# A change to a kernel

A Trainium2 kernel in raw Bass. Each change is traced through the code before it is run; then its result is given, and at the end why.

## The inputs

From the reference program:

~~~python
D_MODEL = 1024
BATCH = 1
SEQ = 512
DEPTH = 1
D_MIX = D_MODEL
ATTN_HEAD_DIM = 64
ATTN_HEADS = (D_MIX // 2) // ATTN_HEAD_DIM
ATTN_KV_HEADS = 2
ATTN_WIDTH = ATTN_HEADS * ATTN_HEAD_DIM
ATTN_KV_WIDTH = ATTN_KV_HEADS * ATTN_HEAD_DIM
WINDOW = 128
BLOCK = 128
ROPE_THETA = 10000.0
GLA_HEADS = 4
GLA_WIDTH = D_MIX - ATTN_WIDTH
GLA_DV = GLA_WIDTH // GLA_HEADS
GLA_DK = GLA_DV // 2
GLA_QK_WIDTH = GLA_HEADS * GLA_DK
GLA_GATE_RANK = 16
GLA_GATE_TAU = 16.0
GLA_CHUNK = 64
D_FF = 2816
PLE_DIM = 256
EPS = 1e-6
IN_SIZES = (ATTN_WIDTH, ATTN_KV_WIDTH, ATTN_KV_WIDTH,
            GLA_QK_WIDTH, GLA_QK_WIDTH, GLA_WIDTH, GLA_GATE_RANK, GLA_WIDTH)
D_IN = sum(IN_SIZES)
DEPTH_2 = 2
MEM_LEN = 256
BLOCK_Q = 128
CONV_W = 3
CONV_CH = D_MODEL // 2
DIFF_HEADS = 4
DIFF_HEAD_DIM = 64
DIFF_V_DIM = 2 * DIFF_HEAD_DIM
DIFF_QK = DIFF_HEADS * 2 * DIFF_HEAD_DIM
DIFF_WIDTH = DIFF_HEADS * DIFF_V_DIM
EVEN_IN = 3 * CONV_CH + 2 * DIFF_QK + DIFF_WIDTH
SB_HEADS = 16
def setup_inputs(seed=0):
    out = dict(first_inputs(seed))
    for name, value in second_inputs(seed + 1).items():
        if name != "x":
            out[name + "_2"] = value
    return out
def setup_inputs(seed=0):
    import zlib
    import numpy as np
    out = dict(_drawn_inputs(seed))
    spreads = {}
    factors = {'q_norm': 8.0,
     'k_norm': 7.386,
     'attn_sinks': 8.0,
     'ple_gate_norm': 4.704,
     'norm_xattn_2': 8.0,
     'norm_mem_2': 8.0,
     'norm_ffn_2': 3.997,
     'even_q_gain_2': 7.149,
     'even_k_gain_2': 7.4,
     'even_subln_2': 6.174,
     'x_q_gain_2': 8.0,
     'x_k_gain_2': 8.0}
    for name, (base, spread) in spreads.items():
        noise = np.random.default_rng([zlib.crc32(name.encode()), seed]).standard_normal(out[name].shape)
        drawn = base * np.exp(spread * noise) if base else spread * noise
        out[name] = __import__('jax').numpy.asarray(drawn.astype(out[name].dtype))
    for name, factor in factors.items():
        out[name] = (out[name] * factor).astype(out[name].dtype)
    return out
~~~

## The kernel

This version passes the check below. Parts that the changes do not touch are left out, as marked.

~~~python
from contextlib import ExitStack
import concourse.bass as bass
import numpy as np
from concourse import mybir
P = 128
SEQ = 512
D = 1024
KT = D // P
DFF = 2816
FT = DFF // P
EPS = 1e-6
NEG = -1e30
TILES = 16
SLAB = TILES * P
NB = SEQ // P
MEM = 256
# ... lines 17 to 20 left out
AX = mybir.AxisListType.X
GROUPS = [8, 8, 6]
DOWN = KT // 2
MLP_SLABS = sum(GROUPS) + DOWN * len(GROUPS)
MIX1_SLABS = 10
MIX1_FIRST = 6
# ... lines 27 to 31 left out
AT_MIX1 = AT_MLP1 + MLP_SLABS
# ... lines 33 to 46 left out
LAM0 = 0.8 - 0.6
SLIDE_ITEMS = [(t, b) for t in range(4) for b in range(NB)]
DIFF_ITEMS = [(h, b) for h in range(4) for b in range(NB)]
CROSS_ITEMS = [(h, half) for h in range(4) for half in range(2)]
# ... lines 51 to 63 left out
LEVELS = 7
def spread_quarters(steps):
    at, ends, i = {}, {}, 0
    for c, n in enumerate(steps):
        for q in range(4):
            at.setdefault(i + q * n // 4, []).append(4 * c + q)
        i += n
        ends[i - 1] = c
    return at, ends
def cut_at(t, kb):
    return [9 * P, 6 * P, 2 * P * (1 + t % 2), P * (t % 2)][kb]
# ... lines 75 to 82 stand in the diff
        out[name] = at
# ... lines 84 to 94 left out
    def done(self, sem):
        k = sem.name
        self.n[k] = self.n.get(k, 0) + 1
        self.eng.wait_ge(sem, self.i * self.per.get(k, 0) + self.n[k])
# ... lines 99 to 106 left out
def build(nc, wstream, gains, conv_w, lam_in, base, rope, later, gla_masks, alibi, gate_up,
          x_in, p_in, mem_in, out):
    ctx = ExitStack()
    with ctx:
        def sb(name, shape, dt=FP32, scope=ctx):
            return scope.enter_context(nc.sbuf_tensor(name, shape, dt))
# ... lines 113 to 124 left out
        w_lo = sb("w_lo", [P, 4, SLAB], FP32R)
# ... lines 126 to 132 stand in the diff
        rs_mem = sb("rs_mem", [P, MEM])
        rs_col = sb("rs_col", [P, 8])
        sums = sb("sums", [P, SEQ])
        ident_r = sb("ident_r", [P, P], FP32R)
        neg_sinks = sb("neg_sinks", [P, 8])
        tmp = sb("tmp", [P, SEQ])
        def gcol(name, k=0, n=1):
            return g_sb[:, GAIN[name] + k:GAIN[name] + k + n]
# ... lines 141 to 150 left out
        with ExitStack() as s:
            m1_gq = sb("m1_gq", [P, 2, SEQ], FP32, s)
            m1_gk = sb("m1_gk", [P, 2, SEQ], FP32, s)
            m1_gv = sb("m1_gv", [P, NB, SEQ], FP32, s)
            m1_gog = sb("m1_gog", [P, 4, SEQ], FP32, s)
            m1_b = sb("m1_b", [P, 2, SEQ], FP32, s)
            m1_q = sb("m1_q", [P, 4, SEQ], FP32, s)
# ... lines 158 to 169 stand in the diff
                gl_mask = sb("gl_mask", [P, (MASKED - 1) * P // 4], FP32, t)
                gl_state = sb("gl_state", [P, NB - 1, 2, P], FP32, t)
# ... lines 172 to 178 left out
        with ExitStack() as s:
            ev_y = sb("ev_y", [P, 4, SEQ], FP32, s)
            ev_q = sb("ev_q", [P, 4, SEQ], FP32, s)
# ... lines 182 to 188 stand in the diff
        with ExitStack() as s:
            cr_q = sb("cr_q", [P, KT, SEQ], FP32, s)
            cr_k = sb("cr_k", [P, KT, MEM], FP32, s)
# ... lines 192 to 196 left out
            cr_s = sb("cr_s", [P, 2, 2, MEM], FP32, s)
# ... lines 198 to 205 left out
        ps = ctx.enter_context(nc.psum_tensor("ps", [P, 8, SEQ], FP32))
# ... lines 207 to 215 left out
        acc_free = sem("acc_free")
# ... lines 217 to 237 left out
        v_step = sem("v_step")
# ... lines 239 to 242 left out
        p_ready = sem("p_ready")
        pt_ready = sem("pt_ready")
        pt_copied = sem("pt_copied")
# ... lines 246 to 252 left out
        z_ready = sem("z_ready")
        soft_ready = sem("soft_ready")
# ... lines 255 to 273 left out
        lam_exps = sem("lam_exps")
# ... lines 275 to 373 left out
        def _(pe):
# ... lines 375 to 495 left out
            def eighth_features(c, e):
                if e == 0:
                    start_slab(c)
                j = e // 4
                for k in range(2 * (e % 4), 2 * (e % 4) + 2):
                    w = slice((j * KT + k) * P, (j * KT + k + 1) * P)
                    mm_(acc(c, j), w_hi[:, c % 4, w], op_hi[:, k, :], start=(k == 0), stop=False)
                    mm_(acc(c, j), w_hi[:, c % 4, w], op_lo[:, k, :], start=False, stop=False)
                    mm = mm_(acc(c, j), w_lo[:, c % 4, w], op_hi[:, k, :], start=False, stop=(k == KT - 1))
                if e == 7:
                    mm.then_inc(slab_done, 1)
            def eighth_positions(c, e):
                if e == 0:
                    start_slab(c)
                r = e // 2
                wh = w_hi[:, c % 4, :].rearrange("p (k n) -> p k n", k=KT)
                wl = w_lo[:, c % 4, :].rearrange("p (k n) -> p k n", k=KT)
                o = acc_rows(c)[:, r, :]
                for k in range(KT // 2 * (e % 2), KT // 2 * (e % 2 + 1)):
                    xh, xl = op_hi[:, k, r * P:(r + 1) * P], op_lo[:, k, r * P:(r + 1) * P]
                    mm_(o, xh, wh[:, k, :], start=(k == 0), stop=False)
                    mm_(o, xl, wh[:, k, :], start=False, stop=False)
                    mm = mm_(o, xh, wl[:, k, :], start=False, stop=(k == KT - 1))
                if e == 7:
                    mm.then_inc(slab_done, 1)
# ... lines 521 to 528 stand in the diff
                        parts = score_parts(i, *items[i])
                        for o, l, r, _ in parts:
                            mm_(o, l, r, start=True, stop=False, skip_group_check=True)
                        for o, _, _, bias in parts:
# ... lines 533 to 548 stand in the diff
                pe.wait_ge(rs_used, job + 1)
# ... lines 550 to 571 left out
            rotate(m1_k[:], job + 4)
            pe.wait_ge(aux["gup"], 16)
            pe.wait_ge(acc_free, c + 2 + 3)
            pe.wait_ge(rot_read, 4)
# ... lines 576 to 582 stand in the diff
            def slide_scores(i, t, b):
                lo = max(b - 1, 0) * P
                w = (b + 1) * P - lo
# ... lines 586 to 594 stand in the diff
                    pe.wait_ge(slide_copied, t)
                for a in range(w):
                    for j in range(2):
                        mm = mm_(ps[64 * j:64 * j + 64, 3, b * P:(b + 1) * P],
                                 m1_v[:, b - w + 1 + a, 64 * j:64 * j + 64],
                                 m1_pt[:, it % 2, (j * w + a) * P:(j * w + a + 1) * P],
# ... lines 601 to 606 stand in the diff
                      slide_between)
            pe.wait_ge(slide_copied, 4)
            pe.wait_ge(e_ready, n["it"])
            def gl_products(l, beside):
                q, k = (m1_gq, m1_gk) if l == 0 else (gl_q, gl_k)
                if l > 0:
                    pe.wait_ge(gl_qk_ready, l)
                for bp in range(2):
                    if 0 < l <= MASKED:
                        pe.wait_ge(gl_a_ready, 2 * (l - 1) + bp + 1)
                    elif l > MASKED:
                        pe.wait_ge(gl_c_ready, 2 * (l - 1 - MASKED) + bp + 1)
                    elif bp:
                        pe.wait_ge(gl_s_ready, NB - 1)
                    for b in range(2):
                        for t in range(2):
                            for j in range(2):
                                o = (2 * b + t) * P
                                at = slice((2 * bp + b) * P, (2 * bp + b + 1) * P)
# ... lines 626 to 633 stand in the diff
            for t in range(2):
# ... lines 635 to 641 stand in the diff
                    for j in range(2):
                        h = 2 * t + j
                        mm = mm_(ps[64 * j:64 * j + 64, 6 + t, b * P:(b + 1) * P],
# ... lines 645 to 654 stand in the diff
                    for j in range(2):
# ... lines 656 to 659 left out
            for bp in range(2):
                pe.wait_ge(gl_c_ready, 2 * (LEVELS - MASKED) + bp + 1)
# ... lines 662 to 728 left out
            def diff_scores(i, h, b):
                w = (b + 1) * P
# ... lines 731 to 737 stand in the diff
                for a in range(b + 1):
# ... lines 739 to 747 left out
            def cross(at, layer):
# ... lines 749 to 803 left out
                i0, N = n["it"], len(CROSS_ITEMS)
# ... lines 805 to 913 left out
        def _(act):
            done = Signals(act).done
            n = {"sq": 0, "job": 0, "tile": 0, "it": 0, "h": 0, "conv": 0, "summed": 0, "xsq": 0, "norm": 0,
                 "used": 0}
            f_ = nc.scalar.activation
            def high(c, off=0, half=0):
                if c >= SLABS:
                    return
                act.wait_ge(w_landed[c % 2], 16 * half + 16 * (c // 2))
                if c >= 4:
                    act.wait_ge(slab_done, off + (c - 3))
                elif c == 3:
                    act.wait_ge(slab_done, off + 1)
                f_(w_hi[:, c % 4, :], w_raw[:, c % 2, :], ACT.Copy).then_inc(w_hi_ready, 1)
            def logs_and_exps():
                nc.scalar.preload_act_table_set("natural_log_exp_and_others")
            def load(name, dst, src):
                act.dma_start(dst, src).then_inc(aux[name], 16)
# ... lines 932 to 993 left out
            def inverse_rms_x(row=rs_x, columns=rs_col[:, 0:NB]):
# ... lines 995 to 999 left out
                for dst, src in pairs:
                    f_(dst, src, ACT.Ln, bias=gcol("eps"), scale=1.0 / D).then_inc(a_step, 1)
# ... lines 1002 to 1005 left out
            def mlp(at, conv=False):
# ... lines 1007 to 1009 left out
                def finish_up(c, f, i):
                    if conv:
                        act.wait_ge(scaled_ready, 8 * i + (n["h"] + f + 1))
                        act.wait_ge(h_ready, 8 * i + (n["h"] + f))
                        for j in range(2):
# ... lines 1015 to 1017 left out
                            f_(conv_buf[:, j, :], u_buf[:, j, :], ACT.Copy, scale=tap).then_inc(tap_ready, 1)
                        act.wait_ge(conv_ready, 8 * i + (n["conv"] + f + 1))
                        f_(sil[:, c % 2, :], conv_buf[:, 0, :], ACT.Silu).then_inc(sil_ready, 1)
                    else:
                        act.wait_ge(scaled_ready, 8 * i + (n["h"] + f + 1))
                        f_(sil[:, c % 2, :], sil[:, c % 2, :], ACT.Silu).then_inc(sil_ready, 1)
# ... lines 1024 to 1035 left out
                    up(at + 24 + f, 16 + f, 0)
                down(at + 24 + GROUPS[2], 0, DOWN - 1)
# ... lines 1038 to 1048 stand in the diff
                        ins = f_(stat[:, st + 6 + j:st + 7 + j], gcol("sinks", sinks + j), ACT.Exp,
                                 bias=stat[:, st + 2 + j:st + 3 + j])
                ins.then_inc(e_ready, 1)
            def copy_turned(it, pt, width, banks):
                act.wait_ge(pt_ready, it + 1)
                if it - n["it"] >= 2:
                    act.wait_ge(pv_ready, it - 1)
                f_(pt[:, it % 2, 0:width], ps[:, banks[it % len(banks)], 0:width], ACT.Copy
# ... lines 1057 to 1071 stand in the diff
                f_(piece_of_slab(w_hi[:, c, :], q), piece_of_slab(w_raw[:, c, :], q), ACT.Copy
                   ).then_inc(piece_hi_ready if q < PIECES - 1 else w_hi_ready, 1)
            logs_and_exps()
            for q in range(PIECES):
# ... lines 1076 to 1079 left out
                for k in range(2 * q, 2 * q + 2):
                    f_(op_hi[:, k, :], x[:, k, :], ACT.Copy, scale=gcol("ffn1", k)).then_inc(op_hi_ready, 1)
# ... lines 1082 to 1087 left out
            f_(ident_r[:], ident, ACT.Copy).then_inc(ident_ready, 1)
# ... lines 1089 to 1097 left out
            f_(m1_band[:], m1_c[:, 2 * SEQ + P:M1C], ACT.Copy).then_inc(band_ready, 1)
# ... lines 1099 to 1114 left out
            f_(sp, m1_la[:].rearrange("p a n -> p (a n)"), ACT.Abs).then_inc(a_step, 1)
            done(a_step)
            f_(sp, sp, ACT.Exp, scale=-1.0).then_inc(a_step, 1)
            done(a_step)
            f_(sp, sp, ACT.Ln, bias=1.0).then_inc(soft_ready, 1)
# ... lines 1120 to 1126 left out
            def to_end():
                act.wait_ge(gl_e_ready, 1)
                for t in range(2):
                    for b in range(NB):
                        at = slice(b * P, (b + 1) * P)
                        ins = f_(m1_la[:, t, at], m1_b[:, t, at], ACT.Exp, scale=-1.0,
                                 bias=m1_b[:, t, (b + 1) * P - 1:(b + 1) * P])
                ins.then_inc(gl_x_ready, 1)
            def level_exp(l):
                act.wait_ge(gl_e_ready, l + 1)
                f_(m1_la[:], m1_la[:], ACT.Exp).then_inc(gl_x_ready, 1)
# ... lines 1138 to 1142 left out
            for t in range(2):
                f_(sq[:, t, 0:(NB - 1) * P], ps[:, 4 + t, 0:(NB - 1) * P], ACT.Copy).then_inc(gl_kn_ready, 1)
            def gl_cornered(l):
                half = 1 << (l - 1)
                for bp in range(2):
                    act.wait_ge(gl_p_ready, 2 * l + bp + 1)
                    if l == MASKED:
                        act.wait_ge(gl_a_ready, 2 * (MASKED - 1) + bp + 1)
                    for j in range(0, P, 2 * half):
                        ins = f_(gl_a[j:j + half, bp, :, j + half:j + 2 * half],
                                 gl_raw(bp)[j:j + half, :, j + half:j + 2 * half], ACT.Copy)
# ... lines 1154 to 1167 stand in the diff
                if h < 3:
# ... lines 1169 to 1187 left out
            def gate(d):
                for j in range(2):
                    act.wait_ge(gate_scaled, 2 * d + j + 1)
                    f_(pl_g[:, j, :], pl_g[:, j, :], ACT.Sigmoid).then_inc(gated, 1)
            for d in range(DOWN - 1):
                high(AT_PLE + 1 + d + 3)
# ... lines 1194 to 1200 stand in the diff
            inverse_rms_x()
            act.wait_ge(aux["bias"], 16)
            for h in range(4):
                ins = f_(ev_bias[:, h, :], ev_s[:, h // 2, h % 2, :], ACT.Copy)
            ins.then_inc(bias_ready, 1)
            for d in range(1, 5):
                high(c + d + 3)
                for t in range(2 * d - 2, 2 * d):
                    square_made(ev_q[:, t, :] if t < 4 else ev_k[:, t - 4, :], c + d - 1)
                for t in range(2):
# ... lines 1211 to 1217 stand in the diff
                      lambda it, i: copy_turned(it, ev_pt, (DIFF_ITEMS[i][1] + 1) * P, [0]),
                      c + EVEN_FIRST, DIFF_ENDS)
            square_made(ev_q[:, 0, :])
# ... lines 1221 to 1226 left out
            def cross(at, layer):
# ... lines 1228 to 1249 left out
                inverse_rms(2 * P, MEM, 2, keys_bank(at))
                high(at + 9)
                i0, N = n["it"], len(CROSS_ITEMS)
                for i in range(N + 1):
# ... lines 1254 to 1260 stand in the diff
                                     accum_out=stat[:, st + 4 + j:st + 5 + j])
                        ins.then_inc(e_ready, 1)
                        if i in CROSS_SUMS:
                            inverse_rms(2 * P, MEM, 2, 2 - keys_bank(at) if CROSS_SUMS[i][1] else keys_bank(at))
# ... lines 1265 to 1285 left out
            f_(od_later[:], od_mask[:], ACT.Copy).then_inc(later_ready, 1)
# ... lines 1287 to 1290 left out
            def soft(t, kb):
                at, w = cut_at(t, kb), SEQ - kb * P
                buf = od_s[:, :, at:at + w]
                act.wait_ge(z_done, NB * t + NB - kb)
                f_(buf, z_of(t, kb), ACT.Exp).then_inc(a_step, 1)
                done(a_step)
                f_(buf, buf, ACT.Ln, bias=1.0).then_inc(sp_ready, 1)
            def weights(t, kb):
                at, w = weight_at(t, kb), SEQ - kb * P
                act.wait_ge(arg_ready, NB * t + NB - kb)
# ... lines 1301 to 1321 left out
        def _(dve):
# ... lines 1323 to 1335 left out
            def apply(dst, src, gain, cols=SEQ, last=True):
                dve.wait_ge(rs_ready, n["job"] + 1)
                ins = v.scalar_tensor_tensor(dst, src, gain, rs[:, n["job"] % 2, 0:cols], ALU.mult, ALU.mult)
                if last:
                    ins.then_inc(rs_used, 1)
                    done(rs_used)
                    n["job"] += 1
                else:
                    ins.then_inc(v_step, 1)
                    done(v_step)
# ... lines 1346 to 1352 left out
            def add_squares(k, cols=SEQ):
                src = sq[:, n["xsq"] % 2, 0:cols]
# ... lines 1355 to 1399 left out
            def keep(c, dsts, scale=None):
                dve.wait_ge(slab_done, c + 1)
                for j, dst in enumerate(dsts):
                    rows = dst.shape[0]
                    if scale is None:
                        ins = v.tensor_tensor(dst, acc(c, j)[0:rows, :], rs_x[0:rows, :], ALU.mult)
                    else:
                        ins = v.scalar_tensor_tensor(dst, acc(c, j), scale, rs_x[:], ALU.mult, ALU.mult)
                    if j == len(dsts) - 1:
                        ins.then_inc(acc_free, 1)
                        done(acc_free)
                    else:
                        ins.then_inc(v_step, 1)
                        done(v_step)
# ... lines 1414 to 1443 left out
            def mlp(at, name, conv=False, scale=0.5, also=None):
                def up(c, f, i):
                    dve.wait_ge(slab_done, 12 * i + (c + 1))
                    if conv:
# ... lines 1448 to 1451 left out
                        for j in range(2):
# ... lines 1453 to 1459 left out
                            v.scalar_tensor_tensor(buf[:, 2:SEQ], u[:, 0:SEQ - 2], w0, buf[:, 2:SEQ],
                                                   ALU.mult, ALU.add).then_inc(v_step if j else conv_ready, 1)
                            done(v_step if j else conv_ready)
                        value = conv_buf[:, 1, :]
                    else:
                        v.tensor_tensor(sil[:, c % 2, :], acc(c, 0), rs_x[:], ALU.mult).then_inc(scaled_ready, 1)
                        done(scaled_ready)
                        v.tensor_tensor(tmp[:], acc(c, 1), rs_x[:], ALU.mult).then_inc(acc_free, 1)
# ... lines 1468 to 1470 left out
                    v.tensor_tensor(tmp[:], sil[:, c % 2, :], value, ALU.mult).then_inc(v_step, 1)
                    done(v_step)
                    slot = f % 8
                    v.tensor_copy(h_hi[:, slot, :], tmp[:]).then_inc(v_step, 1)
                    done(v_step)
                    v.tensor_tensor(h_lo[:, slot, :], tmp[:], h_hi[:, slot, :].bitcast(FP32),
                                    ALU.subtract).then_inc(h_ready, 1)
# ... lines 1478 to 1499 left out
                n["taps"] += 2 * FT if conv else 0
# ... lines 1501 to 1507 stand in the diff
                if sinks is None:
                    v.tensor_scalar(negm, mx, -0.125, None, ALU.mult).then_inc(m_ready, 1)
                else:
# ... lines 1511 to 1526 stand in the diff
                    v.tensor_scalar(b, b, r[:, 1:2], None, ALU.mult).then_inc(p_ready, 1)
                    done(p_ready)
                else:
                    v.tensor_scalar(r[:, 1:2], r[:, 1:2], lam, None, ALU.mult).then_inc(v_step, 1)
                    done(v_step)
                    v.tensor_scalar(a, a, r[:, 0:1], None, ALU.mult).then_inc(v_step, 1)
                    done(v_step)
                    v.scalar_tensor_tensor(a, b, r[:, 1:2], a, ALU.mult, ALU.add).then_inc(p_ready, 1)
# ... lines 1535 to 1555 stand in the diff
                    dve.wait_ge(piece_hi_ready, (PIECES - 1) * c + q + 1)
# ... lines 1557 to 1574 left out
            def rotated(tile):
                dve.wait_ge(rot_ready, n["rot"] + 1)
                v.tensor_tensor(tmp[:], ps[:, 5 + n["rot"] % 2, :], sin, ALU.mult).then_inc(rot_read, 1)
# ... lines 1578 to 1582 left out
                v.tensor_tensor(tile, tile, tmp[:], ALU.add).then_inc(v_step, 1)
                done(v_step)
            keep(c, [m1_q[:, 0, :], m1_q[:, 1, :]])
# ... lines 1586 to 1592 stand in the diff
            for t in range(2, 4):
                head_norm([m1_q[:, t, :]], [gcol("q")])
            dve.wait_ge(slab_done, c + 4)
            v.tensor_tensor(m1_v[:], acc_rows(c + 3)[:, :, 0:P], rs_rows(NB, P), ALU.mult).then_inc(v_step, 1)
# ... lines 1597 to 1604 left out
            rotated(m1_k[:])
            dve.wait_ge(gate_ready, 1)
            for t in range(2):
                v.tensor_scalar(m1_la[:, t, :], ps[:, 6 + t, :], gcol("gate_b", t), None,
# ... lines 1609 to 1627 stand in the diff
                if k == 0:
# ... lines 1629 to 1631 left out
            def slide_out(it, i):
                t, b = SLIDE_ITEMS[i]
                if b == NB - 1:
                    dve.wait_ge(pv_ready, it + 1)
                    v.tensor_copy(m1_q[:, t, :], ps[:, 3, :]).then_inc(slide_copied, 1)
# ... lines 1637 to 1642 stand in the diff
                done(gl_e_ready)
            def gl_decays(l):
# ... lines 1645 to 1648 left out
                v.tensor_tensor(ee[:, :, 0:half], mid, bb[:, :, 0:half], ALU.subtract).then_inc(v_step, 1)
                done(v_step)
                v.tensor_tensor(ee[:, :, half:size], bb[:, :, half:size], mid, ALU.subtract).then_inc(gl_e_ready, 1)
                done(gl_e_ready)
            def from_end():
                dve.wait_ge(gl_x_ready, 2)
                v.tensor_tensor(k_to_end(), m1_gk[:], m1_la[:], ALU.mult).then_inc(gl_kend_ready, 1)
                done(gl_kend_ready)
                gl_decays(1)
# ... lines 1658 to 1664 stand in the diff
                a, b = (0, size) if l == 1 else (half, half)
# ... lines 1666 to 1674 left out
            def gl_masked(l):
                for bp in range(2):
                    dve.wait_ge(gl_p_ready, 2 * l + bp + 1)
                    if l == 0:
                        ins = v.tensor_tensor(gl_a[:, bp, :, :], gl_raw(bp), spread(ident, 8), ALU.mult)
                    else:
                        ins = v.copy_predicated(gl_a[:, bp, :, :], spread(level_mask(l), 8), gl_raw(bp))
                    ins.then_inc(gl_a_ready, 1)
                    done(gl_a_ready)
# ... lines 1684 to 1702 left out
            gl_masked(0)
# ... lines 1704 to 1710 stand in the diff
                    keep(c + 9, [m1_gog[:, 2, :], m1_gog[:, 3, :]])
# ... lines 1712 to 1716 left out
            for h in range(4):
                apply(tmp[:], ps[:, h, :], gcol("gla_out"))
                v.tensor_tensor(tmp[:], tmp[:], m1_gog[:, h, :], ALU.mult).then_inc(v_step, 1)
# ... lines 1720 to 1768 left out
            def convolve(d):
# ... lines 1770 to 1773 left out
                v.tensor_tensor(ev_c[:, 1, :], acc(c + d, 1), rs_x[:], ALU.mult).then_inc(acc_free, 1)
                done(acc_free)
                v.tensor_tensor(ev_c[:, 1, :], ev_c[:, 0, :], ev_c[:, 1, :], ALU.mult).then_inc(v_step, 1)
# ... lines 1777 to 1781 left out
                for back in (1, 2):
                    v.scalar_tensor_tensor(y[:, back:SEQ], u[:, 0:SEQ - back], tap[2 - back],
                                           y[:, back:SEQ], ALU.mult, ALU.add).then_inc(v_step, 1)
# ... lines 1785 to 1800 left out
            for d in range(5):
# ... lines 1802 to 1805 left out
                if d:
                    for t in range(2 * d - 2, 2 * d):
                        head_norm([heads[t]], [gcol("eq" if t < 4 else "ek")])
            keep_rows(c + 5, ev_v[:, :, 256:512])
            dve.wait_ge(aux["lam"], 16)
            pairs = ev_lam[:].rearrange("p (a b) n -> p a b n", b=2)
# ... lines 1812 to 1827 stand in the diff
                    convolve(k)
                else:
                    out_gate(k - 4)
            def diff_out(it, i):
                h, b = DIFF_ITEMS[i]
                if b == NB - 1:
                    dve.wait_ge(pv_ready, it + 1)
                    v.tensor_copy(ev_q[:, h, :], ps[:, 1, :]).then_inc(tile_ready, 1)
                    done(tile_ready)
            attention(len(DIFF_ITEMS),
                      lambda it, i: maxima(it, (DIFF_ITEMS[i][1] + 1) * P),
                      lambda it, i: probabilities(it, ev_s, (DIFF_ITEMS[i][1] + 1) * P, lam=neg_lam),
                      diff_out, diff_between, DIFF_ENDS)
            for t in range(4):
# ... lines 1842 to 1848 stand in the diff
                use_rs_x()
# ... lines 1850 to 1863 left out
                def keep_values(h):
                    c = at + VALUE_SLABS[h]
                    dve.wait_ge(slab_done, c + 1)
                    v.tensor_tensor(cr_v[:, :, h * 256:(h + 1) * 256],
                                    ps[:, 2 - keys_bank(at), :].rearrange("p (a n) -> p a n", a=2),
                                    rs_rows(2, 256, NB), ALU.mult).then_inc(acc_free, 1)
# ... lines 1870 to 1873 left out
                def add_pair(h):
# ... lines 1875 to 1877 left out
                    v.tensor_tensor(a, a, b, ALU.add).then_inc(sq_added, 1)
# ... lines 1879 to 1892 left out
                i0, N = n["it"], len(CROSS_ITEMS)
# ... lines 1894 to 1900 stand in the diff
                        v.tensor_reduce(stat[:, st:st + 2], ps[:, 4 + i % 2, :].rearrange("p (a n) -> p a n", a=2),
                                        AX, ALU.max).then_inc(v_step, 1)
                        done(v_step)
                        v.tensor_scalar(stat[:, st + 2:st + 4], stat[:, st:st + 2], -(2 * P) ** -0.5, None,
# ... lines 1905 to 1911 stand in the diff
                        for d in range(2):
# ... lines 1913 to 1934 left out
            def softplus(t, kb):
# ... lines 1936 to 1944 left out
                v.tensor_tensor(od_lo[:, :, at:at + w], buf, hi.bitcast(FP32), ALU.subtract).then_inc(softplus_cut, 1)
# ... lines 1946 to 2004 left out
def _shape_constants():
# ... lines 2006 to 2025 left out
    alibi = np.concatenate([np.where(dist >= 0, -8 * s * dist, NEG) for s in slopes], axis=1).astype(f)
    return base, rope, later, gla, alibi
def lay_out(i):
# ... lines 2029 to 2035 left out
    slabs = _mlp(i["ffn1_w_gate"][0], i["ffn1_w_up"][0], i["ffn1_w_down"][0])
# ... lines 2037 to 2065 left out
    bp = _by_partition
# ... lines 2067 to 2086 left out
    base, rope, later, gla, alibi = _shape_constants()
# ... lines 2088 to 2110 left out
~~~

## The check

Each version is built for the chip and then run in the instruction-level simulator with its race detector on. The run must end, and the outputs must be finite and agree with the reference within bounds. A version can fail by a data race, a semaphore race, a deadlock, NaN or inf, wrong values, a read of memory that it has not written, or a refusal by the build. The simulator fills memory that was never written with NaN and refuses most reads of bytes that still belong to an earlier tile.

## Change 1, to the kernel above

~~~diff
--- before.py
+++ after.py
@@ -75,8 +75,8 @@
 def weight_at(t, kb):
     return [7 * P, 4 * P, 2 * P, P * (t % 2)][kb]
 SLIDE_ENDS = {7: 0, 15: 1}
-MASKED = 6
-DIFF_QUARTERS, DIFF_ENDS = spread_quarters([3, 2, 3, 2, 3, 2])
+MASKED = 5
+DIFF_QUARTERS, DIFF_ENDS = spread_quarters([3, 3, 3, 3, 3, 2])
 def column_map(sizes):
     at, out = 0, {}
     for name, n in sizes:
@@ -126,7 +126,7 @@
         cbase = sb("cbase", [P, 3, P])
         ident, ones, halves = cbase[:, 0, :], cbase[:, 1, :], cbase[:, 2, :]
         g_sb = sb("g_sb", [P, GAINS])
-        stat = sb("stat", [P, 32])
+        stat = sb("stat", [P, 40])
         sq = sb("sq", [P, 2, SEQ])
         rs = sb("rs", [P, 2, SEQ])
         rs_x = sb("rs_x", [P, SEQ])
@@ -158,12 +158,11 @@
             m1_la = sb("m1_la", [P, 2, SEQ], FP32, s)
             gl_end = sb("gl_end", [P, 2, NB], FP32, s)
             with ExitStack() as t:
-                m1_glr = sb("m1_glr", [16, SEQ], FP32, t)
                 m1_gup = sb("m1_gup", [16, 2, P], FP32, t)
                 m1_k = sb("m1_k", [P, SEQ], FP32, t)
                 m1_v = sb("m1_v", [P, NB, P], FP32, t)
                 m1_band = sb("m1_band", [P, 2 * P], FP32R, t)
-                m1_s = sb("m1_s", [P, 2, 2, 2 * P], FP32, t)
+                m1_s = sb("m1_s", [P, 3, 2, 2 * P], FP32, t)
                 m1_pt = sb("m1_pt", [P, 2, 4 * P], FP32, t)
                 m1_c = sb("m1_c", [P, M1C], FP32, t)
             with ExitStack() as t:
@@ -182,7 +181,7 @@
             ev_k = sb("ev_k", [P, 4, SEQ], FP32, s)
             ev_v = sb("ev_v", [P, NB, SEQ], FP32, s)
             ev_c = sb("ev_c", [P, 2, SEQ], FP32, s)
-            ev_s = sb("ev_s", [P, 2, 2, SEQ], FP32, s)
+            ev_s = sb("ev_s", [P, 3, 2, SEQ], FP32, s)
             ev_pt = sb("ev_pt", [P, 2, SEQ], FP32, s)
             ev_bias = sb("ev_bias", [P, 4, SEQ], FP32R, s)
             ev_lam = sb("ev_lam", [P, 4, 64], FP32, s)
@@ -521,8 +520,7 @@
             def attention(slabs, items, score_parts, p_blocks, outputs, turn_banks, between):
                 i0, N, T = n["it"], len(items), len(turn_banks)
                 pe.wait_ge(rs_used, n["job"])
-                pe.wait_ge(acc_free, slabs + 2)
-                for i in range(N + 2):
+                for i in range(N + 3):
                     if i < N:
                         if i >= 2:
                             pe.wait_ge(e_ready, i0 + i - 1)
@@ -533,16 +531,18 @@
                             mm = mm_(o, ident_r[:], bias, start=False, stop=True, skip_group_check=True)
                         mm.then_inc(s_ready, 1)
                     between(i)
-                    if 1 <= i <= N:
-                        pe.wait_ge(p_ready, i0 + i)
-                        if i - 1 >= T:
-                            pe.wait_ge(pt_copied, i0 + i - T)
-                        for b, src in enumerate(p_blocks(i0 + i - 1, *items[i - 1])):
-                            mm = nc.tensor.transpose(ps[:, turn_banks[(i - 1) % T], b * P:(b + 1) * P], src, ident)
+                    if 2 <= i <= N + 1:
+                        pe.wait_ge(p_ready, i0 + i - 1)
+                        if i == 2:
+                            pe.wait_ge(acc_free, slabs + 2)
+                        if i - 2 >= T:
+                            pe.wait_ge(pt_copied, i0 + i - 1 - T)
+                        for b, src in enumerate(p_blocks(i0 + i - 2, *items[i - 2])):
+                            mm = nc.tensor.transpose(ps[:, turn_banks[(i - 2) % T], b * P:(b + 1) * P], src, ident)
                         mm.then_inc(pt_ready, 1)
-                    if i >= 2:
-                        pe.wait_ge(pt_copied, i0 + i - 1)
-                        outputs(i0 + i - 2, *items[i - 2])
+                    if i >= 3:
+                        pe.wait_ge(pt_copied, i0 + i - 2)
+                        outputs(i0 + i - 3, *items[i - 3])
                 n["it"] += N
             mlp(AT_MLP1)
             def rotate(tile, job):
@@ -576,7 +576,7 @@
             for t in range(2):
                 if t:
                     pe.wait_ge(rs_ready, n["job"])
-                mm = mm_(ps[:, 6 + t, :], m1_gup[:, t, :], m1_glr[:], start=True, stop=True)
+                mm = mm_(ps[:, 6 + t, :], m1_gup[:, t, :], sums[0:16, :], start=True, stop=True)
             mm.then_inc(gate_ready, 1)
             to_features(c + 5)
             n["op"] += KT
@@ -586,9 +586,12 @@
                 return [(ps[:, 4 + 2 * (i % 2) + j, 0:w], m1_q[64 * j:64 * j + 64, t, b * P:(b + 1) * P],
                          m1_k[64 * j:64 * j + 64, lo:(b + 1) * P], m1_band[:, 2 * P - w:2 * P]) for j in range(2)]
             def slide_between(i):
-                (eighth_positions if i < 16 else eighth_features)(AT_MIX1 + MIX1_FIRST + i // 8, i % 8)
+                if i < len(SLIDE_ITEMS):
+                    eighth_positions(AT_MIX1 + MIX1_FIRST + i // 8, i % 8)
+                else:
+                    eighth_features(AT_MIX1 + MIX1_FIRST + i // 8, i % 8)
             def slide_blocks(it, t, b):
-                return [m1_s[:, it % 2, j, a * P:(a + 1) * P] for j in range(2) for a in range(2 if b else 1)]
+                return [m1_s[:, it % 3, j, a * P:(a + 1) * P] for j in range(2) for a in range(2 if b else 1)]
             def slide_out(it, t, b):
                 w = 2 if b else 1
                 if b == 0 and t >= 1:
@@ -601,6 +604,7 @@
                                  start=(a == 0), stop=(a == w - 1))
                 mm.then_inc(pv_ready, 1)
             pe.wait_ge(rot_read, n["rot"])
+            pe.wait_ge(z_ready, 1)
             pe.wait_ge(ident_ready, 1)
             pe.wait_ge(band_ready, 1)
             attention(AT_MIX1 + MIX1_FIRST, SLIDE_ITEMS, slide_scores, slide_blocks, slide_out, [2],
@@ -626,8 +630,8 @@
                                 mm = mm_(ps[:, 4 + 2 * bp + j, o:o + P], k[64 * j:64 * j + 64, t, at],
                                          q[64 * j:64 * j + 64, t, at], start=True, stop=True)
                     mm.then_inc(gl_p_ready, 1)
-                    if beside is not None:
-                        gl_fill(beside + bp)
+                for e in beside:
+                    gl_fill(e)
             def gl_fill(e):
                 eighth_features(AT_MIX1 + MIX1_FIRST + e // 8, e % 8)
             pe.wait_ge(gl_kend_ready, 1)
@@ -635,7 +639,7 @@
                 for b in range(NB - 1):
                     mm = nc.tensor.transpose(ps[:, 4 + t, b * P:(b + 1) * P], k_to_end()[:, t, b * P:(b + 1) * P], ident)
             mm.then_inc(gl_kt_ready, 1)
-            gl_fill(18)
+            gl_fill(19)
             pe.wait_ge(gl_kn_ready, 2)
             for b in range(NB - 1):
                 for t in range(2):
@@ -645,10 +649,10 @@
                                  sq[:, t, b * P + 64 * j:b * P + 64 * j + 64], m1_gv[:, b, h * P:(h + 1) * P],
                                  start=True, stop=True)
             mm.then_inc(gl_u_ready, 1)
-            gl_fill(19)
-            gl_products(0, 20)
+            gl_fill(20)
+            gl_products(0, [21])
             for l in range(1, LEVELS + 1):
-                gl_products(l, 20 + 2 * l if l <= 5 else None)
+                gl_products(l, [20 + 2 * l, 21 + 2 * l] if l <= 5 else [])
             pe.wait_ge(acc_free, AT_MIX1 + MIX1_SLABS + 2)
             for b in range(1, NB):
                 for t in range(2):
@@ -731,7 +735,7 @@
                 return [(ps[:, 4 + 2 * (i % 2) + j, 0:w], ev_q[64 * j:64 * j + 64, h, b * P:(b + 1) * P],
                          ev_k[64 * j:64 * j + 64, h, 0:w], ev_bias[:, h, SEQ - w:SEQ]) for j in range(2)]
             def diff_blocks(it, h, b):
-                return [ev_s[:, it % 2, 0, a * P:(a + 1) * P] for a in range(b + 1)]
+                return [ev_s[:, it % 3, 0, a * P:(a + 1) * P] for a in range(b + 1)]
             def diff_out(it, h, b):
                 if b == 0 and h >= 1:
                     pe.wait_ge(tile_ready, TILES_DIFF + h)
@@ -1038,11 +1042,11 @@
                 n["h"] += FT
                 n["conv"] += FT if conv else 0
                 logs_and_exps()
-            def exponentials(it, s, width, sinks=None):
+            def exponentials(it, s, width, sinks=None, ring=3):
                 act.wait_ge(m_ready, it + 1)
-                st = 16 * (it % 2)
+                st = 10 * (it % 3)
                 for j in range(2):
-                    o = s[:, it % 2, j, 0:width]
+                    o = s[:, it % ring, j, 0:width]
                     ins = f_(o, scores_of(it, j, width), ACT.Exp, bias=stat[:, st + 2 + j:st + 3 + j], scale=0.125,
                              accum_out=stat[:, st + 4 + j:st + 5 + j])
                     if sinks is not None:
@@ -1057,15 +1061,15 @@
                    ).then_inc(pt_copied, 1)
             def attention(N, exps, copies, c, between, beside={}):
                 i0 = n["it"]
-                for i in range(N + 1):
+                for i in range(N + 2):
                     if i < N:
                         exps(i0 + i, i)
                     if i - 1 in between:
                         high(c + between[i - 1] + 3)
                     if i in beside:
                         beside[i]()
-                    if i >= 1:
-                        copies(i0 + i - 1, i - 1)
+                    if i >= 2:
+                        copies(i0 + i - 2, i - 2)
                 n["it"] += N
             def high_piece(c, q):
                 act.wait_ge(piece_landed[c][q], 16)
@@ -1154,14 +1158,15 @@
                     ins.then_inc(gl_c_ready, 1)
             for l in range(2, LEVELS + 1):
                 level_exp(l)
-                if l == 3:
+                if l == 4:
                     high(AT_MIX1 + MIX1_FIRST + 2 + 3)
-            gl_cornered(MASKED)
-            high(AT_MIX1 + MIX1_FIRST + 3 + 3)
+                if l > MASKED:
+                    gl_cornered(l - 1)
+            gl_cornered(LEVELS)
             act.wait_ge(acc_free, AT_MIX1 + MIX1_SLABS + 2)
             f_(m1_gog[:], m1_gog[:], ACT.Silu).then_inc(silu_ready, 1)
             logs_and_exps()
-            gl_cornered(LEVELS)
+            high(AT_MIX1 + MIX1_FIRST + 3 + 3)
             act.wait_ge(gl_o_ready, 1)
             square(ps[:, 0, :])
             for h in range(4):
@@ -1194,7 +1199,7 @@
                 gate(d)
             norm_x("mix0", AT_EVEN, False, lambda: gate(DOWN - 1))
             logs_and_exps()
-            load("bias", ev_s[:].rearrange("p a b n -> p (a b n)"), alibi)
+            load("bias", ev_s[:, 0:2, :, :].rearrange("p a b n -> p (a b n)"), alibi)
             load("lam", ev_lam[:].rearrange("p a n -> p (a n)"), lam_in)
             c = AT_EVEN
             high(c + 3)
@@ -1211,7 +1216,7 @@
                     inverse_rms(64)
             high(c + 5 + 3)
             act.wait_ge(lam_sums, 1)
-            f_(stat[:, 12:14], stat[:, 12:14], ACT.Exp).then_inc(lam_exps, 1)
+            f_(stat[:, 32:34], stat[:, 32:34], ACT.Exp).then_inc(lam_exps, 1)
             act.wait_ge(bias_ready, 1)
             attention(len(DIFF_ITEMS),
                       lambda it, i: exponentials(it, ev_s, (DIFF_ITEMS[i][1] + 1) * P),
@@ -1254,7 +1259,7 @@
                     if i < N:
                         it = i0 + i
                         act.wait_ge(m_ready, it + 1)
-                        st = 16 * (it % 2)
+                        st = 10 * (it % 3)
                         for j in range(2):
                             ins = f_(cr_s[:, it % 2, j, :], ps[:, 4 + i % 2, j * MEM:(j + 1) * MEM], ACT.Exp,
                                      bias=stat[:, st + 2 + j:st + 3 + j], scale=(2 * P) ** -0.5,
@@ -1501,7 +1506,7 @@
                 update_and_norm(at + 24 + GROUPS[2], name, scale, also, early=True, lows=True)
             def maxima(it, width, sinks=None):
                 dve.wait_ge(s_ready, it + 1)
-                st = 16 * (it % 2)
+                st = 10 * (it % 3)
                 mx, negm = stat[:, st:st + 2], stat[:, st + 2:st + 4]
                 v.tensor_reduce(mx, ps[:, 4 + 2 * (it % 2):6 + 2 * (it % 2), 0:width], AX, ALU.max).then_inc(v_step, 1)
                 done(v_step)
@@ -1511,16 +1516,16 @@
                     v.scalar_tensor_tensor(negm, mx, -0.125, neg_sinks[:, sinks:sinks + 2], ALU.mult, ALU.min
                                            ).then_inc(m_ready, 1)
                 done(m_ready)
-            def probabilities(it, s, width, sinks=False, lam=None):
+            def probabilities(it, s, width, sinks=False, lam=None, ring=3):
                 dve.wait_ge(e_ready, it + 1)
-                st = 16 * (it % 2)
+                st = 10 * (it % 3)
                 total, r = stat[:, st + 4:st + 6], stat[:, st + 8:st + 10]
                 if sinks:
                     v.tensor_tensor(total, total, stat[:, st + 6:st + 8], ALU.add).then_inc(v_step, 1)
                     done(v_step)
                 v.reciprocal(r, total).then_inc(v_step, 1)
                 done(v_step)
-                a, b = s[:, it % 2, 0, 0:width], s[:, it % 2, 1, 0:width]
+                a, b = s[:, it % ring, 0, 0:width], s[:, it % ring, 1, 0:width]
                 if lam is None:
                     v.tensor_scalar(a, a, r[:, 0:1], None, ALU.mult).then_inc(v_step, 1)
                     done(v_step)
@@ -1535,21 +1540,21 @@
                     done(p_ready)
             def attention(N, maxs, probs, outs, between, ends, beside={}):
                 i0 = n["it"]
-                for i in range(N + 3):
+                for i in range(N + 4):
                     if i < N:
                         maxs(i0 + i, i)
                     if 1 <= i <= N:
                         probs(i0 + i - 1, i - 1)
-                    if i >= 3:
-                        outs(i0 + i - 3, i - 3)
+                    if i >= 4:
+                        outs(i0 + i - 4, i - 4)
                     if i in ends:
                         between(ends[i])
                     if i in beside:
                         beside[i]()
                 n["it"] += N
-            v.memset(stat[:, 30:31], 0.0).then_inc(acc_free, 1)
+            v.memset(stat[:, 36:37], 0.0).then_inc(acc_free, 1)
             done(acc_free)
-            v.memset(stat[:, 31:32], 0.0).then_inc(acc_free, 1)
+            v.memset(stat[:, 37:38], 0.0).then_inc(acc_free, 1)
             done(acc_free)
             def low_piece(c, q):
                 if q < PIECES - 1:
@@ -1586,7 +1591,7 @@
             keep(c + 1, [m1_q[:, 2, :], m1_q[:, 3, :]])
             for t in range(2):
                 head_norm([m1_q[:, t, :]], [gcol("q")])
-            keep(c + 2, [m1_k[:], m1_glr[:]])
+            keep(c + 2, [m1_k[:], sums[0:16, :]])
             dve.wait_ge(aux["m1_c"], 16)
             for t in range(2):
                 rotated(m1_q[:, t, :])
@@ -1609,19 +1614,6 @@
                                 ALU.add).then_inc(z_ready, 1)
                 done(z_ready)
             keep(c + 5, [m1_gk[:, 0, :], m1_gk[:, 1, :]])
-            dve.wait_ge(z_ready, 2)
-            dve.wait_ge(soft_ready, 1)
-            la = m1_la[:].rearrange("p a n -> p (a n)")
-            v.scalar_tensor_tensor(la, la, 0.0, sq[:].rearrange("p a n -> p (a n)"),
-                                   ALU.min, ALU.subtract).then_inc(v_step, 1)
-            done(v_step)
-            v.tensor_scalar(la, la, 1.0 / 16.0, None, ALU.mult).then_inc(v_step, 1)
-            done(v_step)
-            for t in range(2):
-                for b in range(NB):
-                    at = slice(b * P, (b + 1) * P)
-                    v.tensor_tensor_scan(m1_b[:, t, at], ones, m1_la[:, t, at], 0.0, ALU.mult, ALU.add).then_inc(v_step, 1)
-                    done(v_step)
             v.tensor_scalar(neg_sinks[:], gcol("sinks", 0, 8), -1.0, None, ALU.mult).then_inc(v_step, 1)
             done(v_step)
             def slide_between(k):
@@ -1637,6 +1629,20 @@
                     done(slide_copied)
             b_flat = m1_b[:].rearrange("p a n -> p (a n)")
             e_flat = m1_la[:].rearrange("p a n -> p (a n)")
+            def log_decays():
+                dve.wait_ge(z_ready, 2)
+                dve.wait_ge(soft_ready, 1)
+                v.scalar_tensor_tensor(e_flat, e_flat, 0.0, sq[:].rearrange("p a n -> p (a n)"),
+                                       ALU.min, ALU.subtract).then_inc(v_step, 1)
+                done(v_step)
+                v.tensor_scalar(e_flat, e_flat, 1.0 / 16.0, None, ALU.mult).then_inc(v_step, 1)
+                done(v_step)
+            def running_sums(t):
+                for b in range(NB):
+                    at = slice(b * P, (b + 1) * P)
+                    v.tensor_tensor_scan(m1_b[:, t, at], ones, m1_la[:, t, at], 0.0, ALU.mult, ALU.add
+                                         ).then_inc(v_step, 1)
+                    done(v_step)
             def from_start():
                 dve.wait_ge(gl_x_ready, 1)
                 v.tensor_tensor(rs[:], m1_gq[:], m1_la[:], ALU.mult).then_inc(gl_e_ready, 1)
@@ -1658,7 +1664,7 @@
             attention(len(SLIDE_ITEMS),
                       lambda it, i: maxima(it, 2 * P if SLIDE_ITEMS[i][1] else P, 2 * SLIDE_ITEMS[i][0]),
                       lambda it, i: probabilities(it, m1_s, 2 * P if SLIDE_ITEMS[i][1] else P, sinks=True),
-                      slide_out, slide_between, SLIDE_ENDS, {6: from_start, 10: from_end})
+                      slide_out, slide_between, SLIDE_ENDS, {0: log_decays, 1: lambda: running_sums(0), 2: lambda: running_sums(1), 6: from_start, 10: from_end})
             def gl_scaled(l):
                 half, size = 1 << (l - 1), 1 << l
                 parts = lambda t: t[:].rearrange("p a n -> p (a n)").rearrange("p (a n) -> p a n", n=size)
@@ -1704,7 +1710,8 @@
             for l in range(2, LEVELS + 1):
                 if l > 2:
                     gl_decays(l)
-                gl_masked(l - 1) if l - 1 < MASKED else None
+                if l - 1 < MASKED:
+                    gl_masked(l - 1)
                 if l == 3:
                     keep(c + 8, [m1_gog[:, 0, :], m1_gog[:, 1, :]])
                 elif l == 6:
@@ -1812,16 +1819,16 @@
             v.tensor_tensor(ev_c[:, 0, 0:P].rearrange("p (a n) -> p a n", a=2), pairs[:, :, 0, :],
                             pairs[:, :, 1, :], ALU.mult).then_inc(v_step, 1)
             done(v_step)
-            v.tensor_reduce(stat[:, 12:14], ev_c[:, 0, 0:P].rearrange("p (a n) -> p a n", a=2), AX,
+            v.tensor_reduce(stat[:, 32:34], ev_c[:, 0, 0:P].rearrange("p (a n) -> p a n", a=2), AX,
                             ALU.add).then_inc(lam_sums, 1)
             done(lam_sums)
             dve.wait_ge(lam_exps, 1)
-            neg_lam = stat[:, 14:15]
-            v.tensor_tensor(neg_lam, stat[:, 13:14], stat[:, 12:13], ALU.subtract).then_inc(v_step, 1)
+            neg_lam = stat[:, 34:35]
+            v.tensor_tensor(neg_lam, stat[:, 33:34], stat[:, 32:33], ALU.subtract).then_inc(v_step, 1)
             done(v_step)
             v.tensor_scalar(neg_lam, neg_lam, -LAM0, None, ALU.add).then_inc(v_step, 1)
             done(v_step)
-            v.tensor_scalar(stat[:, 15:16], gcol("subln"), 1.0 - LAM0, None, ALU.mult).then_inc(v_step, 1)
+            v.tensor_scalar(stat[:, 35:36], gcol("subln"), 1.0 - LAM0, None, ALU.mult).then_inc(v_step, 1)
             done(v_step)
             def diff_between(k):
                 if k < 4:
@@ -1842,7 +1849,7 @@
                 operand(t, ev_y[:, t, :])
             dve.wait_ge(tile_ready, TILES_DIFF + 4)
             for h in range(4):
-                apply(tmp[:], ev_q[:, h, :], stat[:, 15:16])
+                apply(tmp[:], ev_q[:, h, :], stat[:, 35:36])
                 operand(4 + h, tmp[:])
             update_and_norm(AT_EVEN + EVEN_SLABS, "x0")
             def cross(at, layer):
@@ -1894,7 +1901,7 @@
                 for i in range(N + 3):
                     it = i0 + i
                     if i < N:
-                        st = 16 * (it % 2)
+                        st = 10 * (it % 3)
                         dve.wait_ge(s_ready, it + 1)
                         if i >= 2:
                             dve.wait_ge(pt_ready, it - 1)
@@ -1905,7 +1912,7 @@
                                         ALU.mult).then_inc(m_ready, 1)
                         done(m_ready)
                     if 1 <= i <= N:
-                        probabilities(it - 1, cr_s, MEM)
+                        probabilities(it - 1, cr_s, MEM, ring=2)
                     if i >= 3 and CROSS_ITEMS[i - 3][1]:
                         h = CROSS_ITEMS[i - 3][0]
                         dve.wait_ge(pv_ready, it - 2)
~~~

### Trace

**Step 1. Hunks in order.**
- `MASKED` 6→5; the diff split becomes `[3,3,3,3,3,2]`.
- `stat` goes from 32 to 40 columns. `m1_glr` is gone. `m1_s` and `ev_s` become three deep.
- PE `attention`: `N + 3` trips, transposes two trips late, outputs three. `acc_free, slabs + 2` moves from before the loop to trip 2.
- Gate matmul reads `sums[0:16, :]`. `slide_between` covers trips 0 to 18; the blocks use `it % 3`.
- New `pe.wait_ge(z_ready, 1)` before the slide attention.
- `gl_products` takes a list of eighths; the fills are renumbered.
- ACT: stride 10 and `it % 3`; copies two trips late; `high` calls and `gl_cornered` moved; the bias load slices `ev_s[:, 0:2]`; lambda goes to columns 32:34.
- DVE: the same ring; outputs four trips late; memsets at 36 and 37; decay work becomes `log_decays` and `running_sums` inside the loop; lambda columns 32 to 35; cross uses `ring=2`.

**Step 2. Diff split.** The sum is 17 and the ends are 2, 5, 8, 11, 14, 16. PE runs trips 0..18, DVE 0..19. ACT runs 0..17 and tests `i - 1`, which reaches 16. Every end is met.

**Step 3. stat.** Slots start at 0, 10, 20 and use offsets 0..9, so the top is 29. Columns 32..37 are separate and below 40. Slot reuse is three items later. `maxima(it)` on DVE follows `probabilities(it - 3)`, which waited `e_ready`, so ACT's bias reads are over.

**Step 4. Score ring.** Could ACT overwrite `m1_s[:, it % 3]` while PE still transposes item it-3? On trip i ACT runs `exps(i)`; on trip i-1 it ran `copies(i - 3)`, whose `pt_ready` wait is for that item's transposes. This also holds for `ev_s`. Cross keeps two slots on ACT and passes `ring=2` on DVE.

**Step 5. Pipeline waits.** Trip 2 on PE: scores 2 wait `e_ready` i0+1, then transposes of item 0 wait `p_ready` i0+1. Trip 3: transposes of item 1 wait `pt_copied` i0+1 with T = 1, and outputs of item 0 wait the same value. Trip 7: outputs of item 4 wait `slide_copied` 1. DVE gives that at its trip 7 after `pv_ready` 4 (PE trip 6), and needs only scores 7, which PE issues earlier in its trip 7. Trip 18: outputs of item 15 wait `pt_copied` i0+16, from ACT's trip 17. No cycle.

**Step 6. Eighths.** Trips 0..15 give positions 0..15 and trips 16..18 give features 16, 17, 18. Fills 19, 20, `[21]`, then l=1: 22, 23, up to l=5: 30, 31. All 32 appear once. Slab 8 ends at l=1, before `keep(c + 8)` at l=3; slab 9 ends at l=5, before `keep(c + 9)` at l=6.

**Step 7. MASKED = 5.** DVE masks levels 0..4; ACT corners 5, 6 (inside the loop at l=6, 7) and 7. Product 5 waits `gl_a_ready` 9 and 10, given by level 4. Product 6 waits `gl_c_ready` 1 and 2, given by cornered level 5. The last wait is 2·2+bp+1, level 7. Level 5 has half 16 and steps 32, so its partitions start at 0, 32, 64, 96. The placement of the low halves beside the moved `high` calls is left out.

**Step 8. sums for m1_glr.** `keep(c + 2, [m1_k[:], sums[0:16, :]])` writes all 16 rows, and the gate matmul waits `acc_free, c + 2 + 3`, which counts that keep. Both are FP32 in SBUF. The rest of `sums`' users are left out.

**Step 9. Moved decays.** `log_decays` runs after `maxs(0)`, the scans after `maxs(1)` and `maxs(2)`. `from_start` at trip 6 and `to_end` follow. The ACT step that exponentiates `m1_b` is in left-out lines, so its order against the scans cannot be settled here; an ACT beside-trip of 3 or more would be covered by `m_ready`.

**Step 10. The moved `acc_free` wait: what else did it order?** Before the change, PE waited `acc_free >= slabs + 2` ahead of all scores. With slabs = AT_MIX1+6, that value includes `keep(c + 5)`. On DVE that keep stands after the gate loop, so both gate reads were finished.

The gate loop reads `ps[:, 6 + t, :]`: t=0 reads bank 6, t=1 reads bank 7. Each pass ends `.then_inc(z_ready, 1)` with `done(z_ready)` inside the loop, so z_ready = 1 means only bank 6 has been read. `log_decays` itself waits `z_ready, 2`, which confirms two increments.

The new line is `pe.wait_ge(z_ready, 1)`. Scores write `ps[:, 4 + 2 * (i % 2) + j, 0:w]`: trip 0 takes banks 4 and 5, trip 1 takes banks 6 and 7. Does anything before trip 1's bank 7 write wait for the second read?

- `e_ready` is waited only for `i >= 2`; `p_ready` and the moved `acc_free` stand at trip 2.
- `rs_used` and `rot_read` count norms and rotations. The last rotation read is in `rotated(m1_k[:])`, before the gate loop.
- `ident_ready` and `band_ready` come from ACT.
- Trip 0's outputs and transposes are skipped.
- `eighth_positions` at trip 0 calls `start_slab`, whose body is left out. A wait for the accumulator pair two slabs back would reach `keep` of slab c+4. That stands before the gate loop, since the gate loop is followed directly by `keep(c + 5)`. A wait for every earlier slab would close the question, but then the explicit wait at trip 2 would add nothing.

**Step 11. Consequence.** DVE's t=1 read of bank 7 and PE's matmul into bank 7 at trip 1 are thus unordered in the printed lines. Both cover all 128 partitions. The Trainium skill's PSUM page says a TensorE write and a VectorE access to one bank and quadrant at once raise a collision and must be semaphore-guarded by bank. Even if timing separates them, no edge stands between them, and a race detector looks for that edge.

**Step 12. Space and bias load.** The slide scope trades 2 KiB of `m1_glr` for 2 KiB in `m1_s`. `ev_s` grows 4 KiB; the total cannot be formed. `ev_s[:, 0:2]` is contiguous, so its flattening holds, and later reads use slots 0 and 1.

**Step 13. Weighing.** The ring, the levels, the eighths and the stat columns close. The bank 7 read against the trip 1 score is the one open access, guarded by a count one short. It comes early, in the first attention. The unseen `start_slab` is the main thing that could rescue it. The forecast is a data race on PSUM bank 7.

Verdict before the run: it fails with a data race (chance of passing: 27 in 100).

### Result

The version failed with a data race.

~~~text
PsumBankConflict: PSUM bank conflict (core 0): PE WRITE(ps) and the earlier DVE READ(ps) both use PSUM bank 7, partitions 0-31, and nothing orders them: the earlier instruction is DVE instruction #241 and engine PE is only synchronized with DVE instructions through #240.
Prior Instruction I-14800 : DVE TensorScalarPtr wait:S[z_ready]>=1 out=[dt.float32@m1_la_set+512:[[1024, 128], [1, 512]]] in=[dt.float32@ps_set+3584:[[4096, 128], [1, 512]], dt.float32@g_sb_set+107:[[141, 128], [1, 1]]] op0=AluOpType.add reverse0=False op1=AluOpType.bypass reverse1=False apply_transpose=False is_tensor_scalar_addr=False is_scalar_tensor_tensor=False is_tensor_tensor_scan=False negate_second_output=False  update:S[z_ready]++1
Current Instruction I-2100 :  PE Matmult out=[dt.float32@ps_set+3584:[[4096, 128], [1, 256]]] in=[dt.float32@m1_k_set+32768:[[512, 64], [1, 256]], dt.float32@m1_q_set+131200:[[2048, 64], [1, 128]]] start_tensor_calc=True stop_tensor_calc=False tile_size=(64, 128) tile_position=(64, 0) 
  Fil
~~~

## Trying a fix

Step 10 found this fault. The matmul I-2100 writes bank 7 (`ps_set+3584`), the second score of trip 1; I-14800, DVE instruction #241, is the gate loop's t=1 read. PE is synchronized only through #240, which fits `pe.wait_ge(z_ready, 1)`. The repair tried here makes PE wait for both `z_ready` increments.

~~~diff
--- before.py
+++ after.py
@@ -605,5 +605,5 @@
                 mm.then_inc(pv_ready, 1)
             pe.wait_ge(rot_read, n["rot"])
-            pe.wait_ge(z_ready, 1)
+            pe.wait_ge(z_ready, 2)
             pe.wait_ge(ident_ready, 1)
             pe.wait_ge(band_ready, 1)
~~~

With a count of 2, both gate reads come before any slide score, so banks 6 and 7 are free. No deadlock is expected: DVE's gate loop precedes its slide attention and waits for `gate_ready`, which PE gives earlier. No space is added. The remaining risk is a second fault that the first hid: the moved scans against ACT's use of `m1_b`, the other users of `sums`, or the reordered `gl_cornered` and `high` calls. Chance of passing: 85 in 100.

The patched version passed the check.

The run confirms that the count of 2 supplies the missing order; the patched version was not run on a chip. The patch cures the fault. It also holds trip 0's scores, which write only banks 4 and 5, until both reads are done; a wait for the count of 2 before trip 1's scores would order bank 7 as well, but it was not tried. The change's other hunks passed together, so none is proven alone.

## Why change 1 failed

A wait on a count protects a bank only if the count reaches an increment that comes with or after that bank's last read. Before the change `pe.wait_ge(acc_free, slabs + 2)` stood ahead of all scores and covered `keep(c + 5)`, which DVE issues after both gate reads. The rule is on the skill's PSUM page: different engines' accesses to one bank and quadrant must be kept apart by a semaphore. On a chip nothing orders the two accesses either, and they would collide if they overlapped in time; no chip was run.

The trace in hindsight. Step 10 decided it, and step 11 gave the matching consequence.

The doubt left on `start_slab` in steps 10 and 13 is settled by the failing run: nothing there ordered bank 7. The patched version also settles, as far as the build and the simulator go, the doubts of step 7 (placement beside the moved `high` calls), step 8 (other users of `sums`), step 9 (the ACT step that exponentiates `m1_b`) and step 12 (space); those rested on left-out lines.

To carry over. When a broad semaphore wait is moved later and a narrower one replaces it, list every access that the old wait ordered, in SBUF as well as in PSUM, and check that the new count or another edge still orders each one before the next access that conflicts with it. A loop that increments once per pass needs the count of the pass that makes the access.
